# A change to a kernel

A Trainium2 kernel in Tile for eight cores. Each change is traced through the code before it is run; then its result is given, and at the end why.

## The inputs

From the reference program:

~~~python
D_MODEL = 2048
BATCH = 1
SEQ = 512
DEPTH = 1
HEAD_DIM = 128
HEADS_PER_GROUP = 4
ATTN_GROUPS = ((128, 1), (512, 4), (2048, 16))
N_ATTN_HEADS = HEADS_PER_GROUP * len(ATTN_GROUPS)
ATTN_OUT_WIDTH = HEADS_PER_GROUP * HEAD_DIM
HQ = N_ATTN_HEADS * HEAD_DIM
SSM_WIDTH = D_MODEL // 2
SSM_GROUP = 16
SSM_GROUPS = SSM_WIDTH // SSM_GROUP
SSM_STATE = 64
D_FF = -(-8 * D_MODEL // (3 * 256)) * 256
IN_SIZES = (HQ, HQ, HQ, SSM_WIDTH, D_MODEL, D_MODEL)
IN_WIDTH = sum(IN_SIZES)
IN_SPLITS = tuple(int(i) for i in np.cumsum(IN_SIZES)[:-1])
EPS = 1e-6
DT_MIN = 1e-3
DT_MAX = 1e-1
kernel_name = 'hybrid_dilated_attn_s5_gated'
_drawn_inputs = setup_float32
def setup_float32(seed: int = 0) -> dict:
    key = jax.random.key(0)
    ks = jax.random.split(key, 24)
    def nrm(k, shape, scale):
        return jax.random.normal(k, shape, jnp.float32) * scale
    def gain(k, n):
        return 1.0 + 0.02 * jax.random.normal(k, (DEPTH, n), jnp.float32)
    g, p, c = SSM_GROUPS, SSM_STATE, SSM_GROUP
    return {
        'x': nrm(ks[0], (BATCH, SEQ, D_MODEL), 1.0),
        'norm_mix_pre': gain(ks[1], D_MODEL),
        'w_in': nrm(ks[2], (DEPTH, D_MODEL, IN_WIDTH), D_MODEL ** -0.5),
        'w_attn_up': nrm(ks[3], (DEPTH, ATTN_OUT_WIDTH, D_MODEL), ATTN_OUT_WIDTH ** -0.5),
        'ssm_a_re': -0.5 + 0.01 * jax.random.normal(ks[4], (DEPTH, g, p), jnp.float32),
        'ssm_a_im': jnp.pi * jnp.arange(p, dtype=jnp.float32)[None, None, :] + 0.01 * jax.random.normal(ks[5], (DEPTH, g, p), jnp.float32),
        'ssm_log_dt': jax.random.uniform(ks[6], (DEPTH, g), jnp.float32, math.log(DT_MIN), math.log(DT_MAX)),
        'ssm_b_re': nrm(ks[7], (DEPTH, g, p, c), (2 * c) ** -0.5),
        'ssm_b_im': nrm(ks[8], (DEPTH, g, p, c), (2 * c) ** -0.5),
        'ssm_c_re': nrm(ks[9], (DEPTH, g, c, p), (2 * p) ** -0.5 * 4.0),
        'ssm_c_im': nrm(ks[10], (DEPTH, g, c, p), (2 * p) ** -0.5 * 4.0),
        'ssm_d': nrm(ks[11], (DEPTH, SSM_WIDTH), 1.0),
        'w_glu_v': nrm(ks[12], (DEPTH, SSM_WIDTH, D_MODEL), SSM_WIDTH ** -0.5),
        'w_glu_g': nrm(ks[13], (DEPTH, SSM_WIDTH, D_MODEL), SSM_WIDTH ** -0.5),
        'w_out': nrm(ks[14], (DEPTH, D_MODEL, D_MODEL), D_MODEL ** -0.5),
        'norm_mix_post': gain(ks[15], D_MODEL),
        'norm_ffn_pre': gain(ks[16], D_MODEL),
        'w_ffn_gate': nrm(ks[17], (DEPTH, D_MODEL, D_FF), D_MODEL ** -0.5),
        'w_ffn_up': nrm(ks[18], (DEPTH, D_MODEL, D_FF), D_MODEL ** -0.5),
        'w_ffn_down': nrm(ks[19], (DEPTH, D_FF, D_MODEL), D_FF ** -0.5),
        'norm_ffn_post': gain(ks[20], D_MODEL),
    }
def setup_float32(seed=0):
    import zlib
    import numpy as np
    out = dict(_drawn_inputs(seed))
    spreads = {}
    factors = {'ssm_a_re': 8.0, 'norm_mix_post': 3.352, 'norm_ffn_pre': 3.499, 'norm_ffn_post': 4.975}
    for name, (base, spread) in spreads.items():
        noise = np.random.default_rng([zlib.crc32(name.encode()), seed]).standard_normal(out[name].shape)
        drawn = base * np.exp(spread * noise) if base else spread * noise
        out[name] = __import__('jax').numpy.asarray(drawn.astype(out[name].dtype))
    for name, factor in factors.items():
        out[name] = (out[name] * factor).astype(out[name].dtype)
    return out
def setup_inputs():
    return {k: jnp.asarray(v).astype(jnp.bfloat16) for k, v in setup_float32(0).items()}
~~~

## The kernel

This version passes the check below. Parts that the changes do not touch are left out, as marked.

~~~python
import math
import concourse.bass as bass
from concourse import mybir
BF = mybir.dt.bfloat16
F32 = mybir.dt.float32
I32 = mybir.dt.int32
ALU = mybir.AluOpType
AF = mybir.ActivationFunctionType
AX = mybir.AxisListType
CORES = ("core_a", "core_b", "hbm")
GROUPS = [list(range(8))]
EPS = 1e-6
NEG = -1.0e30
ROUND = 12582912.0
def input_shard_spec():
    col = (None, None, CORES)
    return {
        "w_attn_up": col,
        "w_glu_v": col,
        "w_glu_g": col,
        "w_out": col,
        "w_ffn_gate": col,
# ... lines 23 to 34 left out
def bc(ap, pos, n):
    shape = list(ap.shape)
    return ap.unsqueeze(pos).broadcast_to(shape[:pos] + [n] + shape[pos:])
def kernel(tc, ins, outs):
    nc = tc.nc
    V, A, G, T, S = nc.vector, nc.scalar, nc.gpsimd, nc.tensor, nc.sync
    out = outs[0]
    pid_s = S.partition_id()
    pid_v = V.partition_id()
    pid_g = G.partition_id()
    def rows(w):
        return w[0].rearrange("(k p) n -> p k n", p=128)
    def mm(o, l, r, st, sp):
        T.matmul(o, lhsT=l, rhs=r, start=st, stop=sp, skip_group_check=True)
# ... lines 49 to 53 left out
    ):
        def acc(name):
            return accp.tile([128, 512], F32, name=name, tag="acc")
        def aux(name, dtype=F32):
            return auxp.tile([128, 512 if dtype == F32 else 1024], dtype, name=name, tag="aux")
        ident = cp.tile([128, 128], BF, name="ident")
        identf = cp.tile([128, 128], F32, name="identf")
        onesf = cp.tile([128, 128], F32, name="onesf")
        onesb = cp.tile([128, 1], BF, name="onesb")
        nhalf = cp.tile([128, 4], F32, name="nhalf")
        V.memset(identf[:], 0.0)
        G.affine_select(out=identf[:], in_=identf[:], pattern=[[-1, 128]], compare_op=ALU.not_equal,
                        fill=1.0, base=0, channel_multiplier=1)
        V.tensor_copy(out=ident[:], in_=identf[:])
# ... lines 68 to 70 left out
        def at(shape, off, name, dtype=BF):
            return mp.tile(shape, dtype, name=name, offset=off)
        O_XG, O_X16, O_QK, O_W8, O_W4 = 16384, 32768, 57344, 81920, 90112
        O_WUP, O_GL, O_ATT, O_TA, O_C = 94208, 96256, 104448, 108544, 112640
        CH = 5632
        xT = at([128, 16, 512], 0, "xT")
# ... lines 77 to 86 left out
        att_all = at([128, 8, 256], O_ATT, "att_all")
        ta = at([128, 2, 512], O_TA, "ta")
        ts_ = at([128, 2, 512], O_TA + 2048, "ts_")
        xown_f = cp.tile([128, 2, 512], BF, name="xown_f")
        xgo = cp.tile([128, 2, 512], BF, name="xgo")
        y_own = cp.tile([128, 512], BF, name="y_own")
        att_own = cp.tile([128, 256], BF, name="att_own")
        gna = cp.tile([16, 128], BF, name="gna")
        gns = cp.tile([34, 128], BF, name="gns")
        gT = cp.tile([128, 64], F32, name="gT")
        gg = cp.tile([128, 16], F32, name="gg")
        gsq = cp.tile([128, 2, 3], BF, name="gsq")
        gfs = cp.tile([128, 256], F32, name="gfs")
        gfp = cp.tile([128, 256], BF, name="gfp")
        ssq = cp.tile([128, 4], F32, name="ssq")
        r_ct = cp.tile([128, 4], F32, name="r_ct")
        rb = cp.tile([128, 512], F32, name="rb")
        x2tok = cp.tile([128, 4, 256], BF, name="x2tok")
        with tc.sbuf_pool(name="ph1", bufs=1) as p1:
# ... lines 106 to 108 left out
            ar1 = p1.tile([8, 2, 64], BF, name="ar1")
            arow = p1.tile([8, 2, 2, 64], BF, name="arow")
            lrow = p1.tile([8, 1], BF, name="lrow")
            Bt = p1.tile([128, 2, 4, 16], BF, name="Bt")
            cr1 = p1.tile([128, 2, 64], BF, name="cr1")
            crow = p1.tile([128, 2, 2, 64], BF, name="crow")
            drow = p1.tile([128, 1], BF, name="drow")
            def load_x(i):
                S.dma_start(out=x_tok[:, :, i * 512:(i + 1) * 512], in_=xs[:, :, i * 512:(i + 1) * 512])
            def norm_rows(nm):
                return ins[nm][0].rearrange("(k p) -> k p", p=128)
            load_x(0)
            A.dma_start(out=gna[:], in_=norm_rows("norm_mix_pre"))
# ... lines 122 to 126 left out
            def load_ga(i):
                S.dma_start(out=wga[:, 4 * i:4 * i + 4, :], in_=wv_in[:, 4 * i:4 * i + 4, bass.ds(5632 + pid_s * 256, 256)])
# ... lines 129 to 141 left out
            S.dma_start(out=gns[32:34, :], in_=ins["norm_mix_post"][0, bass.ds(pid_s * 256, 256)].rearrange("(k p) -> k p", p=128))
            def head(t, base):
                return wv_in[:, :, bass.ds(base + h_s * 128, 128)]
            S.dma_start(out=wk[0][:], in_=head(0, 1536))
# ... lines 146 to 153 left out
            wgs = at([128, 16, 256], O_W8, "wgs")
            S.dma_start(out=wgs[:], in_=wv_in[:, :, bass.ds(7680 + pid_s * 256, 256)])
            S.dma_start(out=wup[:], in_=rows(ins["w_attn_up"]))
            S.dma_start(out=wgv, in_=rows(ins["w_glu_v"]))
            S.dma_start(out=wgg, in_=rows(ins["w_glu_g"]))
            S.dma_start(out=gfp[:], in_=ins["norm_ffn_post"][0].partition_broadcast(128))
            Zb = p1.tile([128, 8, 2, 4, 32], BF, name="Zb")
            WC = p1.tile([128, 2, 9, 4, 32], BF, name="WC")
            KD = p1.tile([128, 8, 128], BF, name="KD")
            G.memset(Zb[:], 0.0)
            G.memset(WC[:], 0.0)
            G.memset(KD[:], 0.0)
            gpa = aux("gpa", BF)
            T.transpose(gpa[:, 0:16], gna[:], ident[0:16, 0:16])
            V.tensor_copy(out=gT[:, 0:16], in_=gpa[:, 0:16])
            cid = p1.tile([128, 2, 8], I32, name="cid")
            cidf = p1.tile([128, 2, 8], F32, name="cidf")
            hp = p1.tile([128, 2], F32, name="hp")
            G.iota(cid[:, 0, :], pattern=[[1, 4], [0, 2]], base=0, channel_multiplier=0)
            G.iota(cid[:, 1, :], pattern=[[0, 4], [1, 2]], base=0, channel_multiplier=0)
            V.tensor_copy(out=cidf[:], in_=cid[:])
            V.tensor_copy(out=hp[:], in_=cidf[:, :, bass.ds(pid_v, 1)].rearrange("p a b -> p (a b)"))
            par_v = pid_v % 2
            par_g = pid_g % 2
            def f4(name, *shape):
                return p1.tile([128] + list(shape), F32, name=name)
            def w4(name, *shape, dtype=F32):
                return p1.tile([128] + list(shape), dtype, name=name, tag="t2k", bufs=6)
            lrowb = p1.tile([8, 128], BF, name="lrowb")
# ... lines 183 to 189 left out
            for ri in range(2):
                T.transpose(pps[:, 128 + ri * 128:256 + ri * 128], crow[:, ri].rearrange("g d p -> g (d p)"), ident[:])
            prm = f4("prm", 3, 4)
            Cs = f4("Cs", 2, 4, 16)
            pv3 = pps[:, 0:24].rearrange("p (t q s) -> p t q s", t=3, s=2)
            cv = pps[:, 128:384].rearrange("p (r q s c) -> p r q s c", r=2, q=4, s=2)
            for s in range(2):
                h0 = slice(s * 64, s * 64 + 64)
                V.tensor_copy(out=prm[h0], in_=pv3[h0, :, :, s])
                for ri in range(2):
                    V.tensor_copy(out=Cs[h0, ri], in_=cv[h0, ri, :, s, :])
# ... lines 201 to 206 left out
            kki = p1.tile([128, 4, 9], I32, name="kki")
            kkf = f4("kkf", 4, 9)
            nni = p1.tile([128, 4, 64], I32, name="nni")
# ... lines 210 to 237 left out
            sqj = p1.tile([128, 512], BF, name="sqj")
            sst = p1.tile([128, 4, 4], F32, name="sst")
            g0, g1, ups = acc("gap"), acc("gap"), acc("ups")
            def ga_mm(kb):
                for k in range(4 * kb, 4 * kb + 4):
                    for j, p in ((0, g0), (1, g1)):
                        mm(p[:], wga[:, k, j * 128:(j + 1) * 128], xg[:, k, :], k == 0, k == 15)
# ... lines 245 to 277 left out
            dg = p1.tile([128, 4, 128], F32, name="dg", tag="t2k", bufs=6)
# ... lines 279 to 283 left out
            rb_own = p1.tile([128, 256], F32, name="rb_own")
            r_own = p1.tile([128, 2], F32, name="r_own")
# ... lines 286 to 319 left out
            V.tensor_tensor(out=Bb[:, 1], in0=b1[:], in1=b2[:], op=ALU.add)
            nCs = f4("nCs", 2, 4, 16)
            V.tensor_scalar(out=nCs[:], in0=Cs[:], scalar1=-1.0, scalar2=None, op0=ALU.mult)
            gps = aux("gps", BF)
            T.transpose(gps[:, 0:34], gns[:], ident[0:34, 0:34])
            V.tensor_copy(out=gT[:, 16:50], in_=gps[:, 0:34])
            V.tensor_tensor(out=gg[:], in0=gT[:, 16:32], in1=gT[:, 32:48], op=ALU.mult)
            V.memset(gsq[:], 1.0)
            g2 = cp.tile([128, 2], F32, name="g2")
            V.tensor_tensor(out=g2[:], in0=gT[:, 48:50], in1=gT[:, 48:50], op=ALU.mult)
            V.tensor_copy(out=gsq[:, :, 1], in_=g2[:])
            V.tensor_tensor(out=gsq[:, :, 2], in0=g2[:], in1=gsq[:, :, 1], op=ALU.subtract)
            sl = p1.tile([128, 3], F32, name="sl")
            c23 = -math.log(2.0) * 8.0 / 12.0
            for g in range(3):
                V.tensor_scalar(out=sl[:, g:g + 1], in0=hp[:, 0:1], scalar1=c23, scalar2=c23 * (4 * g + 1),
                                op0=ALU.mult, op1=ALU.add)
            A.activation(out=sl[:], in_=sl[:], func=AF.Exp)
            V.tensor_scalar(out=sl[:], in0=sl[:], scalar1=-1.0, scalar2=None, op0=ALU.mult)
            pmask = p1.tile([128, 4], F32, name="pmask")
            G.memset(pmask[:], 0.0)
            for q in range(4):
                G.memset(pmask[q * 32:(q + 1) * 32, q:q + 1], 1.0)
            d0i = w4("d0i", 512, dtype=I32)
            d1i = p1.tile([128, 128], I32, name="d1i")
            d0 = w4("d0", 512)
            d1 = f4("d1", 128)
            G.iota(d0i[:], pattern=[[-1, 2], [-2, 2], [-4, 128]], base=0, channel_multiplier=4)
            G.iota(d1i[:], pattern=[[-4, 128]], base=0, channel_multiplier=4)
            V.tensor_copy(out=d0[:], in_=d0i[:])
            V.tensor_copy(out=d1[:], in_=d1i[:])
            bias = f4("bias", 2, 768)
            e0, e1 = w4("e0", 512), w4("e1", 512)
            for t in range(2):
                V.tensor_scalar(out=e0[:], in0=d0[:], scalar1=hp[:, 1:2], scalar2=2.0 * t, op0=ALU.add, op1=ALU.add)
                V.scalar_tensor_tensor(out=e1[:], in0=e0[:], scalar=-128.0, in1=e0[:], op0=ALU.add, op1=ALU.mult)
                V.tensor_scalar(out=e1[:], in0=e1[:], scalar1=0.5, scalar2=NEG, op0=ALU.is_gt, op1=ALU.mult)
                V.scalar_tensor_tensor(out=bias[:, t, 0:512], in0=e0[:], scalar=sl[:, 0:1], in1=e1[:], op0=ALU.mult, op1=ALU.add)
            m1, m2 = f4("m1", 128), f4("m2", 128)
            d1m = p1.tile([128, 128], I32, name="d1m")
            V.tensor_scalar(out=m1[:], in0=d1[:], scalar1=-0.5, scalar2=NEG, op0=ALU.is_lt, op1=ALU.mult)
            V.scalar_tensor_tensor(out=bias[:, 0, 512:640], in0=d1[:], scalar=sl[:, 1:2], in1=m1[:], op0=ALU.mult, op1=ALU.add)
            V.tensor_scalar(out=d1m[:], in0=d1i[:], scalar1=15, scalar2=None, op0=ALU.bitwise_and)
            V.tensor_scalar(out=m2[:], in0=d1m[:], scalar1=0.5, scalar2=NEG, op0=ALU.is_gt, op1=ALU.mult)
            V.tensor_tensor(out=m2[:], in0=m2[:], in1=m1[:], op=ALU.add)
            V.scalar_tensor_tensor(out=bias[:, 0, 640:768], in0=d1[:], scalar=sl[:, 2:3], in1=m2[:], op0=ALU.mult, op1=ALU.add)
            G.tensor_copy(out=bias[:, 1, 512:768], in_=bias[:, 0, 512:768])
            V.tensor_copy(out=xown_f[:], in_=xT[:, bass.ds(pid_v * 2, 2), :])
            for j in range(2):
                V.tensor_scalar(out=xgo[:, j, :], in0=xown_f[:, j, :], scalar1=gT[:, 48 + j:49 + j], scalar2=None, op0=ALU.mult)
            drf = f4("drf", 1)
            V.tensor_copy(out=drf[:], in_=drow[:])
            QT = p1.tile([128, 3, 256], BF, name="QT")
            KT0 = p1.tile([128, 512], BF, name="KT0")
            KT12 = p1.tile([128, 2, 256], BF, name="KT12")
            V0 = p1.tile([128, 4, 128], BF, name="V0")
            V12 = p1.tile([128, 2, 256], BF, name="V12")
            u_t = p1.tile([128, 512], BF, name="u_t")
            WBT = p1.tile([128, 8, 2, 128], BF, name="WBT")
            y_all = at([128, 8, 512], O_QK + 8192, "y_all")
            def proj(w, nm):
                p = acc(nm)
                for k in range(16):
                    mm(p[:], w[:, k, :], xg[:, k, :], k == 0, k == 15)
                return p
            def gate_out(p, dst):
                gtmp = p1.tile([128, 512], F32, name="gtmp", bufs=2)
                V.tensor_tensor(out=gtmp[:], in0=p[:], in1=rb[:], op=ALU.mult)
                A.activation(out=dst, in_=gtmp[:], func=AF.Tanh, scale=0.5)
            def own(w, nm):
                p = acc(nm)
                for k in range(16):
                    mm(p[:, 0:256], w[:, k, :], x_own[:, k, :], k == 0, k == 15)
                return p
            def own_out(p, dst):
                V.tensor_tensor(out=dst, in0=p[:, 0:256], in1=rb_own[:], op=ALU.mult)
            def powers(which, ri):
                n = 8 if which == "B" else 9
                src = Bb if which == "B" else (Cs if ri == 0 else nCs)
                q1, q2 = w4("q1", 4, 9, 16), w4("q2", 4, 9, 16)
                La, Lb = (Lre, Lim) if ri == 0 else (Lim, Lre)
                G.tensor_tensor(out=q1[:, :, 0:n], in0=bc(La[:, :, 0:n], 3, 16), in1=bc(src[:, 0], 2, n), op=ALU.mult)
                last = G.tensor_tensor(out=q2[:, :, 0:n], in0=bc(Lb[:, :, 0:n], 3, 16), in1=bc(src[:, 1], 2, n), op=ALU.mult)
                for s in range(2):
                    h0 = slice(s * 64, s * 64 + 64)
                    c0 = slice(s * 16, s * 16 + 16)
                    o = Zb[h0, :, ri, :, c0] if which == "B" else WC[h0, ri, :, :, c0]
                    V.tensor_tensor(out=o, in0=q1[h0, :, 0:n].rearrange("p q k c -> p k q c"),
                                    in1=q2[h0, :, 0:n].rearrange("p q k c -> p k q c"),
                                    op=ALU.subtract if ri == 0 else ALU.add)
                return last
            cc_ = tc.collective(replica_groups=GROUPS, shared_outs=[y_all[:], att_all[:]], sems=2)
            with cc_ as cc, tc.manual_schedule(engines=ordered):
# ... lines 413 to 418 left out
                for q in range(4):
                    V.tensor_scalar(out=u4[:, q, :], in0=u_t[:], scalar1=pmask[:, q:q + 1], scalar2=None, op0=ALU.mult)
                powers("B", 1)
                gate_out(g1, ta[:, 1, :])
# ... lines 423 to 426 left out
                for hb in range(2):
                    zp = aux("zp", BF)
                    for kk in range(4):
                        for ri in range(2):
                            i = kk * 2 + ri
                            T.transpose(zp[:, i * 128:(i + 1) * 128],
                                        Zb[:, hb * 4 + kk, ri].rearrange("p q c -> p (q c)"), ident[:])
                    A.activation(out=WBT[:, hb * 4:hb * 4 + 4], in_=zp[:].rearrange("p (k r m) -> p k r m", k=4, r=2), func=AF.Copy)
                own_out(q0, QT[:, 0, :])
                k1 = own(wk[1], "k1p")
                last_q = powers("C", 1)
                kp = aux("kp")
                for q in range(4):
                    for ri in range(2):
                        mm(kp[q * 32:(q + 1) * 32, 0:256], Zb[:, 0, ri, q, :], WC[:, ri, 0:8, q, :], ri == 0, ri == 1)
                own_out(k1, KT12[:, 0, :])
                vps = aux("vps")
# ... lines 444 to 448 left out
                for q in range(4):
                    h0 = slice(q * 32, q * 32 + 32)
                    V.tensor_copy(out=KD[h0, :, q * 32:q * 32 + 32], in_=kp[h0, 0:256].rearrange("p (k c) -> p k c", k=8))
                V.scalar_tensor_tensor(out=KD[:, 0, :], in0=identf[:], scalar=drf[:, 0:1], in1=KD[:, 0, :], op0=ALU.mult, op1=ALU.add)
                k2 = own(wk[2], "k2p")
                z1, z2, zz = w4("z1", 2, 4, 64), w4("z2", 2, 4, 64), w4("zz", 2, 4, 64)
                V.tensor_tensor(out=z1[:], in0=vv, in1=cc2[:], op=ALU.mult)
                V.tensor_tensor(out=z2[:, 0], in0=vv[:, 1], in1=ssn, op=ALU.mult)
# ... lines 457 to 465 left out
                Sx = p1.tile([128, 2, 4, 65], BF, name="Sx")
# ... lines 467 to 487 left out
                for t in range(2):
# ... lines 489 to 491 left out
                    mx = p1.tile([128, 1], F32, name="mx", bufs=2)
                    V.tensor_reduce(out=mx[:], in_=s_[:], axis=AX.X, op=ALU.max, negate=True)
                    P_ = p1.tile([128, 768], BF, name="P_", bufs=2)
                    sm = p1.tile([128, 1], F32, name="sm", bufs=2)
# ... lines 496 to 513 left out
                inc = cc.remote_dma_broadcast_einops(y_all[:], y_own[:], remote_sem=cc.sems[0], repeat="R p f -> S p R f")
                cc.wait_inc(cc.sems[0], inc, acquire=[y_all[:]])
                v12 = acc("v12p")
                for t in range(2):
# ... lines 518 to 521 left out
                for t in range(2):
# ... lines 523 to 525 left out
                    PT = p1.tile([128, 768], BF, name="PT", bufs=2)
# ... lines 527 to 533 left out
                for t in range(2):
                    for j in range(6):
                        vl = V0[:, j, :] if j < 4 else V12[:, t, (j - 4) * 128:(j - 3) * 128]
                        mm(ops_[:, t * 128:(t + 1) * 128], vl, PTs[t][:, j * 128:(j + 1) * 128], j == 0, j == 5)
                V.tensor_copy(out=att_own[:], in_=ops_[:, 0:256])
                inc = cc.remote_dma_broadcast_einops(att_all[:], att_own[:], remote_sem=cc.sems[1], repeat="R p f -> S p R f")
                cc.wait_inc(cc.sems[1], inc, acquire=[att_all[:]])
                for k in range(8, 16):
                    mm(s0[:], wgs[:, k, 0:128], xg[:, k, :], False, k == 15)
                gate_out(s0, ts_[:, 0, :])
                gate_out(proj(wgs[:, :, 128:256], "gsp"), ts_[:, 1, :])
            for k in range(16):
                sx = G.tensor_scalar(out=xT[:, k, :], in0=xT[:, k, :], scalar1=gT[:, 32 + k:33 + k], scalar2=0.0, op0=ALU.mult, op1=ALU.add)
                tc.add_manual_dep(sx.ins, last_q.ins.name, mybir.DependencyInfo(mybir.DependencyClass.NoSync, mybir.DependencyReason.DATA), reason="order")
        with tc.sbuf_pool(name="ph2", bufs=1, reuse_waits="tile") as p2:
            wout = at([128, 16, 256], O_QK, "wout")
            wdh = at([128, 4, 256], O_X16 + 4 * CH, "wdh")
            dn = ins["w_ffn_down"][0].rearrange("(r f) n -> r f n", r=8)
            chunks = []
            for i, off in enumerate((O_C, O_C + CH, O_X16, O_X16 + CH, O_X16 + 2 * CH, O_X16 + 3 * CH, O_QK + 16384, O_XG)):
                chunks.append(at([128, 2, 1408], off, "wc%d" % i))
            def wgt(k):
                return chunks[k // 2][:, k % 2, 0:640]
            def wut(k):
                return chunks[k // 2][:, k % 2, 768:1408]
            def wht(k):
                return chunks[k // 2][:, k % 2, 640:768]
            def load_chunk(i, dep=None):
                t = chunks[i]
                if dep is not None:
                    for c in (0, 704, 768):
                        V.tensor_copy(out=t[0:1, 0, c:c + 1], in_=dep)
                for c, n, nm, o in ((0, 704, "w_ffn_gate", 0), (704, 64, "w_ffn_up", 640), (768, 640, "w_ffn_up", 0)):
                    S.dma_start(out=t[:, :, c:c + n], in_=rows(ins[nm])[:, 2 * i:2 * i + 2, o:o + n])
# ... lines 568 to 574 left out
            mg_all = [p2.tile([128, 8, 2, 256], BF, name="mg_all%d" % h, tag="hB%d" % h) for h in range(2)]
            m_all = [p2.tile([128, 8, 2, 256], BF, name="m_all%d" % h, tag="m%d" % h) for h in range(2)]
            st_all = [p2.tile([128, 8, 8], F32, name="st_all%d" % h) for h in range(2)]
            fs_all = [p2.tile([128, 8, 1], F32, name="fs_all%d" % h) for h in range(4)]
            orow = out[0].rearrange("(i r) d -> r i d", r=4)
            def bcast(cc, i, dst, src, pat):
                inc = cc.remote_dma_broadcast_einops(dst, src, remote_sem=cc.sems[i], repeat=pat)
                cc.wait_inc(cc.sems[i], inc, acquire=[dst])
            def rsqrt(dst, src, mul):
                V.tensor_scalar(out=dst, in0=src, scalar1=EPS / mul, scalar2=None, op0=ALU.add)
                G.tensor_tensor(out=dst, in0=dst, in1=nhalf[:, 0:dst.shape[-1]], op=ALU.pow)
# ... lines 586 to 589 left out
            def stage_glu(h):
# ... lines 591 to 596 left out
                tg = p2.tile([128, 512], BF, name="tg", bufs=2)
                A.activation(out=tg[:], in_=pgt[:], func=AF.Tanh, scale=0.5)
                s1 = p2.tile([128, 2, 256], F32, name="s1") if h else at([128, 2, 256], O_QK + 16384 + CH, "s1_0", F32)
# ... lines 600 to 602 left out
            def stage_c(cc, h):
                hs = slice(h * 256, (h + 1) * 256)
                mg = p2.tile([128, 2, 256], BF, name="mg", bufs=2)
# ... lines 606 to 615 left out
            def d_mm(h, j, ks):
                if pms[h][j] is None:
                    pms[h][j] = acc("pm")
                for k in ks:
                    mm(pms[h][j][:, 0:256], wout[:, k, j * 128:(j + 1) * 128], mg_all[h][:, k // 2, k % 2, :], k == 0, k == 15)
            sqs = [None, None]
            def d_out(cc, h, j, sem):
                if j == 0:
                    m_own[h] = p2.tile([128, 2, 256], BF, name="mo", bufs=2)
                    sqs[h] = at([128, 2, 2, 256], (O_ATT, O_GL)[h], "sq3_%d" % h)
                hs = slice(h * 256, (h + 1) * 256)
                pj = pms[h][j][:, 0:256]
                V.tensor_copy(out=m_own[h][:, j], in_=pj)
                A.activation(out=sqs[h][:, 0, j], in_=pj, func=AF.Square)
                V.tensor_tensor(out=sqs[h][:, 1, j], in0=m_own[h][:, j], in1=xgo[:, j, hs], op=ALU.mult)
                if sem is not None:
                    bcast(cc, sem, m_all[h][:, :, j, :], m_own[h][:, j], "R p f -> S p R f")
            sps = [None, None]
            def d_sum(h, j):
                if sps[h] is None:
                    sps[h] = aux("sp")
                for t in range(2):
                    ts = slice(t * 128, (t + 1) * 128)
                    mm(sps[h][:, t * 4:t * 4 + 3], sqs[h][:, 0, j, ts], gsq[:, j, 0:3], j == 0 and t == 0, j == 1)
                    mm(sps[h][:, t * 4 + 3:t * 4 + 4], sqs[h][:, 1, j, ts], gsq[:, j, 0:1], False, j == 1)
            def d_stat(cc, h, sem):
                st = p2.tile([128, 8], F32, name="st", bufs=2)
                V.tensor_copy(out=st[:], in_=sps[h][:, 0:8])
                bcast(cc, sem, st_all[h][:], st[:], "R p f -> S p R f")
# ... lines 645 to 648 left out
            def diag(src, nm):
                d = p2.tile([128, 2, 128], F32, name="d" + nm, tag="dsp", bufs=2)
                for t in range(2):
                    V.tensor_scalar(out=d[:, t, :], in0=identf[:], scalar1=src[:, t:t + 1], scalar2=S1, op0=ALU.mult, op1=ALU.mult)
                return d
            def spread(d, nm):
                p = aux("p" + nm)
                mm(p[:, 0:256], onesf[:], d[:].rearrange("p a b -> p (a b)"), True, True)
                return p
            def e_r1(h):
                tots[h] = p2.tile([128, 2, 4], F32, name="tot", bufs=2)
                V.tensor_reduce(out=tots[h][:].rearrange("p a b -> p (a b)"), in_=st_all[h][:].rearrange("p r f -> p f r"), axis=AX.X, op=ALU.add)
                rrs[h] = p2.tile([128, 2, 2], F32, name="rr", bufs=2)
                rsqrt(rrs[h][:, 0, :], tots[h][:, :, 0], 0.25 / 2048)
                rb1s[h] = spread(diag(rrs[h][:, 0, :], "r1"), "r1")
            def e_h2(h, *ks):
                hs = slice(h * 256, (h + 1) * 256)
                tks = []
                for k in ks:
                    tk = p2.tile([128, 256], BF, name="tk", bufs=4)
                    V.scalar_tensor_tensor(out=tk[:], in0=m_all[h][:, k // 2, k % 2, :], scalar=gg[:, k:k + 1], in1=rb1s[h][:, 0:256], op0=ALU.mult, op1=ALU.mult)
                    tks.append(tk)
                for k, tk in zip(ks, tks):
                    V.tensor_tensor(out=h2s[h][:, k, :], in0=tk[:], in1=xT[:, k, hs], op=ALU.add)
            def e_r2(h):
                tot, rr = tots[h], rrs[h]
                e1_ = p2.tile([128, 2], F32, name="e1_", bufs=2)
                V.tensor_tensor(out=e1_[:], in0=tot[:, :, 1], in1=tot[:, :, 2], op=ALU.add)
                V.scalar_tensor_tensor(out=e1_[:], in0=e1_[:], scalar=S1, in1=rr[:, 0, :], op0=ALU.mult, op1=ALU.mult)
                V.scalar_tensor_tensor(out=e1_[:], in0=tot[:, :, 3], scalar=2.0, in1=e1_[:], op0=ALU.mult, op1=ALU.add)
                V.scalar_tensor_tensor(out=e1_[:], in0=e1_[:], scalar=S1, in1=rr[:, 0, :], op0=ALU.mult, op1=ALU.mult)
                V.tensor_tensor(out=e1_[:], in0=e1_[:], in1=ssq[:, 2 * h:2 * h + 2], op=ALU.add)
                rsqrt(rr[:, 1, :], e1_[:], 1.0 / 2048)
            def e_r2b(h):
                p = spread(diag(rrs[h][:, 1, :], "r2"), "r2")
                o = p2.tile([128, 256], F32, name="or2", bufs=2)
                A.activation(out=o[:], in_=p[:, 0:256], func=AF.Copy)
                rb2[h] = o
            def e_own(h):
                hs = slice(h * 256, (h + 1) * 256)
                x2o = p2.tile([128, 2, 256], BF, name="x2o", bufs=1)
                for j in range(2):
                    t3 = p2.tile([128, 256], F32, name="t3", tag="w1k", bufs=3)
                    V.scalar_tensor_tensor(out=t3[:], in0=m_own[h][:, j, :], scalar=gT[:, 48 + j:49 + j], in1=rb1s[h][:, 0:256], op0=ALU.mult, op1=ALU.mult)
                    V.tensor_tensor(out=x2o[:, j, :], in0=t3[:], in1=xown_f[:, j, hs], op=ALU.add)
                tp = aux("x2p", BF)
                for t in range(2):
                    for j in range(2):
                        T.transpose(tp[:, t * 256 + j * 128:t * 256 + (j + 1) * 128], x2o[:, j, t * 128:(t + 1) * 128], ident[:])
                A.activation(out=x2tok[:, 2 * h:2 * h + 2, :].rearrange("p a b -> p (a b)"), in_=tp[:, 0:512], func=AF.Copy)
            def new_h2(h):
                h2s[h] = at([128, 16, 256], (O_XG + 8192, O_W8)[h], "h2_%d" % h)
            fps = [None, None]
            def ffn_first(h, k):
                if fps[h] is None:
                    fps[h] = [acc("fp"), acc("fp"), acc("fp")]
                p0, p1_, ph = fps[h]
                h2 = h2s[h]
                first, last = k == korder[0], k == korder[15]
                mm(ph[:, 0:256], wht(k), h2[:, k, :], first, last)
                for i, p in ((0, p0), (1, p1_)):
                    for a, w in ((0, wgt), (1, wut)):
                        mm(p[:, a * 256:(a + 1) * 256], w(k)[:, i * 128:(i + 1) * 128], h2[:, k, :], first and a == 0, last)
            def ffn(cc, h, base):
                h2 = h2s[h]
                r2b = rb2[h]
                hidH = p2.tile([64, 256], BF, name="hidH", bufs=2)
                hidA = p2.tile([128, 2, 256], BF, name="hidA", bufs=2)
                hidB = p2.tile([128, 3, 256], BF, name="hidB", bufs=2)
                def act(tu, up, dst, n):
                    th = p2.tile([128, 256], BF, name="th", bufs=3)
                    A.activation(out=th[0:n], in_=tu, func=AF.Tanh, scale=0.5)
                    hv = p2.tile([128, 256], BF, name="hv", bufs=3)
                    V.scalar_tensor_tensor(out=hv[0:n], in0=th[0:n], scalar=1.0, in1=tu, op0=ALU.add, op1=ALU.mult)
                    V.tensor_tensor(out=dst, in0=hv[0:n], in1=up, op=ALU.mult)
                def pair_out(ps, dst):
                    tu = p2.tile([128, 2, 256], BF, name="tu", bufs=3)
                    V.tensor_tensor(out=tu[:], in0=ps[:].rearrange("p (a f) -> p a f", a=2), in1=bc(r2b[:], 1, 2), op=ALU.mult)
                    act(tu[:, 0], tu[:, 1], dst, 128)
                p0, p1_, ph = fps[h]
                tg = p2.tile([64, 256], BF, name="tgh", bufs=2)
                tu_ = p2.tile([64, 256], BF, name="tuh", bufs=2)
                V.tensor_tensor(out=tg[:], in0=ph[0:64, 0:256], in1=r2b[0:64], op=ALU.mult)
                V.tensor_tensor(out=tu_[:], in0=ph[64:128, 0:256], in1=r2b[64:128], op=ALU.mult)
                act(tg[:], tu_[:], hidH[:], 64)
                bcast(cc, base, hH[:, h], hidH[:], "R p f -> S p R f")
                if h == 0:
                    for i in range(2):
                        V.tensor_copy(out=wdB[0:1, i, 0, 0:1], in_=hidH[0:1, 0:1])
                    for r in (6, 7):
                        load_down(r, wdB[:, r - 6])
                for s in range(2):
                    S.dma_start(out=hh[h][s * 64:(s + 1) * 64], in_=hH[:, h, s::2, :])
                pair_out(p0, hidA[:, 0])
                pair_out(p1_, hidA[:, 1])
                bcast(cc, base + 1, hA[h][:], hidA[:], "R p i f -> S p R i f")
                for i in range(2, 5):
                    p = acc("fp")
                    for a, w in ((0, wgt), (1, wut)):
                        for k in range(16):
                            mm(p[:, a * 256:(a + 1) * 256], w(k)[:, i * 128:(i + 1) * 128], h2[:, k, :], k == 0, k == 15)
                    pair_out(p, hidB[:, i - 2])
                bcast(cc, base + 2, hB[h][:], hidB[:], "R p i f -> S p R i f")
            wds = []
            V.tensor_scalar(out=gfs[:], in0=gfp[:], scalar1=math.sqrt(2048.0), scalar2=None, op0=ALU.mult)
            def wdr(r):
                return wds[0][0][:, r] if r < 6 else wds[0][1][:, r - 6]
            def down(cc, h, t, base):
                ct = 2 * h + t
                tt = slice(t * 128, (t + 1) * 128)
                p = acc("dp")
                n = 0
                for r in range(8):
                    for i in range(2):
                        mm(p[:, 0:256], hA[h][:, r, i, tt], wdr(r)[:, i, :], n == 0, False)
                        n += 1
                for j in range(4):
                    mm(p[:, 0:256], hh[h][:, j, tt], wdh[:, j, :], False, False)
                for r in range(8):
                    for i in range(3):
                        mm(p[:, 0:256], hB[h][:, r, i, tt], wdr(r)[:, 2 + i, :], False, r == 7 and i == 2)
                fs = p2.tile([128, 1], F32, name="fs", bufs=2)
                fj = p2.tile([128, 256], BF, name="fj", bufs=1)
                A.activation(out=fj[:], in_=p[:, 0:256], func=AF.Square, accum_out=fs[:])
                bcast(cc, base, fs_all[ct][:], fs[:], "R p f -> S p R f")
                f1 = p2.tile([128, 256], F32, name="f1", tag="w1k", bufs=3)
                V.tensor_tensor(out=f1[:], in0=p[:, 0:256], in1=gfs[:], op=ALU.mult)
                return f1
            def finish(cc, ct, f1, *sems):
                r3 = p2.tile([128, 2], F32, name="r3", bufs=2)
                V.tensor_reduce(out=r3[:, 0:1], in_=fs_all[ct][:].rearrange("p r f -> p (r f)"), axis=AX.X, op=ALU.add)
                rsqrt(r3[:, 1:2], r3[:, 0:1], 0.25 / 2048)
                fo = p2.tile([128, 256], BF, name="fo", bufs=2)
                V.scalar_tensor_tensor(out=fo[:], in0=f1[:], scalar=r3[:, 1:2], in1=x2tok[:, ct, :], op0=ALU.mult, op1=ALU.add)
                emit(cc, ct, sems, fo)
            def emit(cc, ct, sems, fo):
                r4 = 2 * (ct & 1) + (ct >> 1)
                n = 128 // len(sems)
                for i, sem in enumerate(sems):
                    ps = slice(i * n, (i + 1) * n)
                    dst = fo_all[ct][ps]
                    bcast(cc, sem, dst, fo[ps], "R p f -> S p R f")
                    S.dma_start(out=orow[r4, ps], in_=dst.rearrange("p r f -> p (r f)"))
            new_h2(0)
            with tc.collective(replica_groups=GROUPS, sems=8,
                               shared_outs=[t[:] for t in mg_all + m_all + st_all]) as cc:
                with tc.manual_schedule(engines=ordered | {mybir.EngineType.Pool}):
# ... lines 796 to 833 left out
                    e_own(0)
            hA = [at([128, 8, 2, 256], o, "hA%d" % h) for h, o in ((0, O_QK + 8192),)]
            hA.append(p2.tile([128, 8, 2, 256], BF, name="hA1", tag="hB1"))
            hB = [p2.tile([128, 8, 3, 256], BF, name="hB0", tag="hB0"), at([128, 8, 3, 256], O_WUP, "hB1")]
            hH = p2.tile([64, 2, 8, 256], BF, name="hH", tag="m0")
            hh = [at([128, 4, 256], O_TA + 2048 * h, "hh%d" % h) for h in range(2)]
            fo_all = [p2.tile([128, 8, 256], BF, name="fo_all0", tag="m1")]
            tail = ordered | {mybir.EngineType.Pool}
            wdB = at([128, 2, 5, 256], O_QK, "wdB")
            def load_down(r, t):
                S.dma_start(out=t, in_=dn[r, 0:640].rearrange("(i p) n -> p i n", p=128))
            with tc.collective(replica_groups=GROUPS, sems=8,
                               shared_outs=[t[:] for t in [hH] + hA + hB + [fs_all[0], fo_all[0]]]) as cc:
# ... lines 847 to 861 left out
                with tc.manual_schedule(engines=tail):
                    finish(cc, 0, down(cc, 0, 0, 6), 7)
            fo_all += [at([128, 8, 256], O_X16 + i * 4096, "fo_all%d" % i) for i in range(1, 4)]
            with tc.collective(replica_groups=GROUPS, sems=7,
                               shared_outs=[t[:] for t in fs_all[1:] + fo_all[1:]]) as cc:
                with tc.manual_schedule(engines=tail):
                    finish(cc, 1, down(cc, 0, 1, 0), 1)
                    finish(cc, 2, down(cc, 1, 0, 2), 3)
                    finish(cc, 3, down(cc, 1, 1, 4), 5, 6)
~~~

## The check

Each version is built for the chip and then run in the instruction-level simulator with its race detector on. The run must end, and the outputs must be finite and agree with the reference within bounds. A version can fail by a data race, a semaphore race, a deadlock, NaN or inf, wrong values, a read of memory that it has not written, or a refusal by the build. The simulator fills memory that was never written with NaN and refuses most reads of bytes that still belong to an earlier tile. Tile gives a tile its slot at its first write; tiles of one tag take their slots in the order in which the code first writes them, while other ready work may be reordered; a deadlock over slots is found when the kernel is built.

## Change 1, to the kernel above

~~~diff
--- before.py
+++ after.py
@@ -332,10 +332,10 @@
             sl = p1.tile([128, 3], F32, name="sl")
             c23 = -math.log(2.0) * 8.0 / 12.0
             for g in range(3):
-                V.tensor_scalar(out=sl[:, g:g + 1], in0=hp[:, 0:1], scalar1=c23, scalar2=c23 * (4 * g + 1),
+                G.tensor_scalar(out=sl[:, g:g + 1], in0=hp[:, 0:1], scalar1=c23, scalar2=c23 * (4 * g + 1),
                                 op0=ALU.mult, op1=ALU.add)
             A.activation(out=sl[:], in_=sl[:], func=AF.Exp)
-            V.tensor_scalar(out=sl[:], in0=sl[:], scalar1=-1.0, scalar2=None, op0=ALU.mult)
+            G.tensor_scalar(out=sl[:], in0=sl[:], scalar1=-1.0, scalar2=None, op0=ALU.mult)
             pmask = p1.tile([128, 4], F32, name="pmask")
             G.memset(pmask[:], 0.0)
             for q in range(4):
@@ -346,27 +346,24 @@
             d1 = f4("d1", 128)
             G.iota(d0i[:], pattern=[[-1, 2], [-2, 2], [-4, 128]], base=0, channel_multiplier=4)
             G.iota(d1i[:], pattern=[[-4, 128]], base=0, channel_multiplier=4)
-            V.tensor_copy(out=d0[:], in_=d0i[:])
-            V.tensor_copy(out=d1[:], in_=d1i[:])
+            G.tensor_copy(out=d0[:], in_=d0i[:])
+            G.tensor_copy(out=d1[:], in_=d1i[:])
             bias = f4("bias", 2, 768)
             e0, e1 = w4("e0", 512), w4("e1", 512)
             for t in range(2):
-                V.tensor_scalar(out=e0[:], in0=d0[:], scalar1=hp[:, 1:2], scalar2=2.0 * t, op0=ALU.add, op1=ALU.add)
-                V.scalar_tensor_tensor(out=e1[:], in0=e0[:], scalar=-128.0, in1=e0[:], op0=ALU.add, op1=ALU.mult)
-                V.tensor_scalar(out=e1[:], in0=e1[:], scalar1=0.5, scalar2=NEG, op0=ALU.is_gt, op1=ALU.mult)
-                V.scalar_tensor_tensor(out=bias[:, t, 0:512], in0=e0[:], scalar=sl[:, 0:1], in1=e1[:], op0=ALU.mult, op1=ALU.add)
+                G.tensor_scalar(out=e0[:], in0=d0[:], scalar1=hp[:, 1:2], scalar2=2.0 * t, op0=ALU.add, op1=ALU.add)
+                G.scalar_tensor_tensor(out=e1[:], in0=e0[:], scalar=-128.0, in1=e0[:], op0=ALU.add, op1=ALU.mult)
+                G.tensor_scalar(out=e1[:], in0=e1[:], scalar1=0.5, scalar2=NEG, op0=ALU.is_gt, op1=ALU.mult)
+                G.scalar_tensor_tensor(out=bias[:, t, 0:512], in0=e0[:], scalar=sl[:, 0:1], in1=e1[:], op0=ALU.mult, op1=ALU.add)
             m1, m2 = f4("m1", 128), f4("m2", 128)
             d1m = p1.tile([128, 128], I32, name="d1m")
-            V.tensor_scalar(out=m1[:], in0=d1[:], scalar1=-0.5, scalar2=NEG, op0=ALU.is_lt, op1=ALU.mult)
-            V.scalar_tensor_tensor(out=bias[:, 0, 512:640], in0=d1[:], scalar=sl[:, 1:2], in1=m1[:], op0=ALU.mult, op1=ALU.add)
-            V.tensor_scalar(out=d1m[:], in0=d1i[:], scalar1=15, scalar2=None, op0=ALU.bitwise_and)
-            V.tensor_scalar(out=m2[:], in0=d1m[:], scalar1=0.5, scalar2=NEG, op0=ALU.is_gt, op1=ALU.mult)
-            V.tensor_tensor(out=m2[:], in0=m2[:], in1=m1[:], op=ALU.add)
-            V.scalar_tensor_tensor(out=bias[:, 0, 640:768], in0=d1[:], scalar=sl[:, 2:3], in1=m2[:], op0=ALU.mult, op1=ALU.add)
+            G.tensor_scalar(out=m1[:], in0=d1[:], scalar1=-0.5, scalar2=NEG, op0=ALU.is_lt, op1=ALU.mult)
+            G.scalar_tensor_tensor(out=bias[:, 0, 512:640], in0=d1[:], scalar=sl[:, 1:2], in1=m1[:], op0=ALU.mult, op1=ALU.add)
+            G.tensor_scalar(out=d1m[:], in0=d1i[:], scalar1=15, scalar2=None, op0=ALU.bitwise_and)
+            G.tensor_scalar(out=m2[:], in0=d1m[:], scalar1=0.5, scalar2=NEG, op0=ALU.is_gt, op1=ALU.mult)
+            G.tensor_tensor(out=m2[:], in0=m2[:], in1=m1[:], op=ALU.add)
+            G.scalar_tensor_tensor(out=bias[:, 0, 640:768], in0=d1[:], scalar=sl[:, 2:3], in1=m2[:], op0=ALU.mult, op1=ALU.add)
             G.tensor_copy(out=bias[:, 1, 512:768], in_=bias[:, 0, 512:768])
-            V.tensor_copy(out=xown_f[:], in_=xT[:, bass.ds(pid_v * 2, 2), :])
-            for j in range(2):
-                V.tensor_scalar(out=xgo[:, j, :], in0=xown_f[:, j, :], scalar1=gT[:, 48 + j:49 + j], scalar2=None, op0=ALU.mult)
             drf = f4("drf", 1)
             V.tensor_copy(out=drf[:], in_=drow[:])
             QT = p1.tile([128, 3, 256], BF, name="QT")
@@ -408,7 +405,7 @@
                                     in1=q2[h0, :, 0:n].rearrange("p q k c -> p k q c"),
                                     op=ALU.subtract if ri == 0 else ALU.add)
                 return last
-            cc_ = tc.collective(replica_groups=GROUPS, shared_outs=[y_all[:], att_all[:]], sems=2)
+            cc_ = tc.collective(replica_groups=GROUPS, shared_outs=[y_all[:], att_all[:]], sems=24)
             with cc_ as cc, tc.manual_schedule(engines=ordered):
                 V.tensor_tensor(out=u_t[:].rearrange("c (i b p) -> c p b i", b=2, p=2),
                                 in0=ups[:].rearrange("c (p b i) -> c p b i", p=2, b=2),
@@ -448,7 +445,7 @@
                         mm(vv[:, ri], WBT[:, 7 - j, ri, :], u4v[:, j], j == 0, j == 7)
                 for q in range(4):
                     h0 = slice(q * 32, q * 32 + 32)
-                    V.tensor_copy(out=KD[h0, :, q * 32:q * 32 + 32], in_=kp[h0, 0:256].rearrange("p (k c) -> p k c", k=8))
+                    A.activation(out=KD[h0, :, q * 32:q * 32 + 32], in_=kp[h0, 0:256].rearrange("p (k c) -> p k c", k=8), func=AF.Copy)
                 V.scalar_tensor_tensor(out=KD[:, 0, :], in0=identf[:], scalar=drf[:, 0:1], in1=KD[:, 0, :], op0=ALU.mult, op1=ALU.add)
                 k2 = own(wk[2], "k2p")
                 z1, z2, zz = w4("z1", 2, 4, 64), w4("z2", 2, 4, 64), w4("zz", 2, 4, 64)
@@ -542,6 +539,9 @@
                     mm(s0[:], wgs[:, k, 0:128], xg[:, k, :], False, k == 15)
                 gate_out(s0, ts_[:, 0, :])
                 gate_out(proj(wgs[:, :, 128:256], "gsp"), ts_[:, 1, :])
+            G.tensor_copy(out=xown_f[:], in_=xT[:, bass.ds(pid_g * 2, 2), :])
+            for j in range(2):
+                G.tensor_scalar(out=xgo[:, j, :], in0=xown_f[:, j, :], scalar1=gT[:, 48 + j:49 + j], scalar2=0.0, op0=ALU.mult, op1=ALU.add)
             for k in range(16):
                 sx = G.tensor_scalar(out=xT[:, k, :], in0=xT[:, k, :], scalar1=gT[:, 32 + k:33 + k], scalar2=0.0, op0=ALU.mult, op1=ALU.add)
                 tc.add_manual_dep(sx.ins, last_q.ins.name, mybir.DependencyInfo(mybir.DependencyClass.NoSync, mybir.DependencyReason.DATA), reason="order")
@@ -837,13 +837,12 @@
             hB = [p2.tile([128, 8, 3, 256], BF, name="hB0", tag="hB0"), at([128, 8, 3, 256], O_WUP, "hB1")]
             hH = p2.tile([64, 2, 8, 256], BF, name="hH", tag="m0")
             hh = [at([128, 4, 256], O_TA + 2048 * h, "hh%d" % h) for h in range(2)]
-            fo_all = [p2.tile([128, 8, 256], BF, name="fo_all0", tag="m1")]
             tail = ordered | {mybir.EngineType.Pool}
             wdB = at([128, 2, 5, 256], O_QK, "wdB")
             def load_down(r, t):
                 S.dma_start(out=t, in_=dn[r, 0:640].rearrange("(i p) n -> p i n", p=128))
-            with tc.collective(replica_groups=GROUPS, sems=8,
-                               shared_outs=[t[:] for t in [hH] + hA + hB + [fs_all[0], fo_all[0]]]) as cc:
+            with tc.collective(replica_groups=GROUPS, sems=6,
+                               shared_outs=[t[:] for t in [hH] + hA + hB]) as cc:
                 new_h2(1)
                 e_r1(1)
                 e_r2(1)
@@ -859,12 +858,10 @@
                 for k in korder:
                     ffn_first(1, k)
                 ffn(cc, 1, 3)
+            fo_all = [at([128, 8, 256], O_X16 + i * 4096, "fo_all%d" % i) for i in range(4)]
+            with tc.collective(replica_groups=GROUPS, sems=9, stream="tail",
+                               shared_outs=[t[:] for t in fs_all + fo_all]) as cc:
                 with tc.manual_schedule(engines=tail):
-                    finish(cc, 0, down(cc, 0, 0, 6), 7)
-            fo_all += [at([128, 8, 256], O_X16 + i * 4096, "fo_all%d" % i) for i in range(1, 4)]
-            with tc.collective(replica_groups=GROUPS, sems=7,
-                               shared_outs=[t[:] for t in fs_all[1:] + fo_all[1:]]) as cc:
-                with tc.manual_schedule(engines=tail):
-                    finish(cc, 1, down(cc, 0, 1, 0), 1)
-                    finish(cc, 2, down(cc, 1, 0, 2), 3)
-                    finish(cc, 3, down(cc, 1, 1, 4), 5, 6)
+                    for ct in range(4):
+                        f1 = down(cc, ct // 2, ct % 2, 2 * ct)
+                        finish(cc, ct, f1, *((2 * ct + 1,) if ct < 3 else (7, 8)))
~~~

### Trace

1. Hunks in order.
 - H1: the `sl` slope arithmetic goes from V to G; the Exp stays on A.
 - H2: the `d0`, `d1`, `e0`, `e1`, `m1`, `d1m`, `m2` and `bias` arithmetic goes from V to G (tag `t2k` for `d0i`, `d0`, `e0`, `e1`). The `xown_f`/`xgo` block leaves this place.
 - H3: first collective, `sems=2` becomes `sems=24`.
 - H4: the `KD` copies out of PSUM tile `kp` go from V to A.
 - H5: `xown_f`/`xgo` reappear on G after the first collective, before the in-place scaling of `xT`, indexed by `pid_g`.
 - H6: `fo_all0` with tag `m1` goes away; the FFN collective has 6 sems and shares `hH`, `hA`, `hB`.
 - H7: one tail collective, `sems=9, stream="tail"`, shares four `fs_all` and four `fo_all` at `O_X16 + i*4096`; a loop runs `ct` 0 to 3.

2. H1 order. `G.tensor_scalar(out=sl[:, g:g + 1], in0=hp[:, 0:1] ...)` runs for columns 0, 1 and 2, with scalar2 = c23·1, c23·5 and c23·9. A then takes Exp over `sl`, and G negates it. `hp` is written by V before that. The chain G to A to G crosses engines, and Tile derives each wait from tile accesses. The values match the old ones: same operands, same operators. Every operand is SBUF fp32, so the Trainium skill's rule that GPSIMD cannot reach PSUM is not touched.

3. H2 order between Pool cores. Can a Pool instruction read what another Q7 core is still writing? The skill warns that consecutive Pool instructions are no barrier between cores, but core k serves partitions 16k to 16k+15 of every instruction. Here `d0i`, `d0`, `e0`, `e1` and `bias` all span partitions 0 to 127 at the same start, so each core reads only its own rows. The hazard of that warning does not arise.

4. H2 operands. `e0` takes `hp[:, 1:2]` as pointer scalar and 2.0·t as immediate. For t=0, e0 = d0 + hp; for t=1, two more. `e1 = (e0-128)*e0`, then is_gt 0.5 times NEG, then `bias[:, t, 0:512] = e0*sl0 + e1`. The shapes are 512 wide throughout. Pointer scalars on G already occur in the printed `G.tensor_scalar(... scalar1=gT[:, 32 + k:33 + k] ...)`. `G.scalar_tensor_tensor` is new on this engine in the printed code, and the skill states no bar against it.

5. `d1m`: `G.tensor_scalar(out=d1m[:], in0=d1i[:], scalar1=15, scalar2=None, op0=ALU.bitwise_and)` on int32. Is a bitwise operation legal on Pool? The skill describes raw-bit mode for the Vector engine and says nothing for or against it on GPSIMD. If accepted, 4·(p−j) & 15 yields an exact small integer, and is_gt 0.5 reads it converted. A build refusal here stays a residual risk that no printed line settles.

6. `t2k` slots, six of them. Printed tiles near here are `dg`, `d0i`, `d0`, `e0`, `e1`, then four pairs `q1`, `q2`, then `z1`, `z2`, `zz`. `d0i` is last read by the G copy to `d0`; `d0`, `e0` and `e1` are last read at t=1 on G. The later `q1`/`q2` are first written on G too, so those releases precede them in the code order of the same engine. Could G wait on a V tile that waits on G? The last readers of `q1` and `q2` are the V ops of the same `powers` call. No cycle is seen among printed lines; parts of lines 210 to 319, with the tiles in them, are left out.

7. Does the first phase get `bias` in time? The scores in lines 489 to 491 are left out, but `bias` is written before the collective in code order, including `G.tensor_copy(out=bias[:, 1, 512:768], in_=bias[:, 0, 512:768])`, which follows both G writes of `bias[:, 0, 512:768]`. Any V reader waits through Tile.

8. H3. `cc.sems[0]` and `cc.sems[1]` are the only printed uses; the other 22 are idle. Totals asked for: 24+8+6+9 = 47 against 2+8+8+7 = 25 before. With Tile's 27 the sum is 74, below the 256 on the core, of which some are reserved. Runtime reservations are not counted in the skill's text.

9. H4. For q=0, A reads `kp[0:32, 0:256]` (256 fp32 in one bank) as 8×32 and writes `KD[0:32, :, 0:32]`; for q=3, partitions 96 to 127. ScalarE may read PSUM and write bf16 to SBUF. `kp` is written by eight matmuls, two per quadrant, all earlier. The following `V.scalar_tensor_tensor(out=KD[:, 0, :] ...)` reads and writes KD after A, a tracked RAW across engines. Can fixed order on A and V cycle? A needs PE's `kp` and G's `KD` memset; both are earlier in code and neither needs a later V instruction. Bank conflict with V: no printed V instruction reads `kp` any more.

10. H5. Who reads `xown_f` and `xgo`? Outside the moved block itself, printed readers are `d_out` (`xgo[:, j, hs]`) and `e_own` (`xown_f[:, j, hs]`), both in phase 2, after the new writes. `x_own` in `own` is another name. `gT[:, 48:50]` is filled by the `gps` copy of columns 16 to 49.

11. Does the copy see unscaled `xT`? The copy reads blocks 2·pid and 2·pid+1, then the loop over k overwrites all 16 blocks. Code order is copy, then scale, a WAR that Tile tracks over the `xT` tile; core 0 takes blocks 0 and 1, core 7 blocks 14 and 15. `add_manual_dep` concerns only the scaling. `scalar2=0.0` with add leaves xgo's value as before.

12. H6 and H7 semaphores. FFN uses base 0 (0 to 2) and base 3 (3 to 5): six exactly. Tail: ct=0 uses 0 and 1; ct=1 uses 2 and 3; ct=2 uses 4 and 5; ct=3 uses 6, then 7 and 8. All nine are distinct, one broadcast and one wait each. For ct=3 the two halves are partitions 0 to 63 and 64 to 127. No semaphore serves two increments.

13. Memory of `fo_all`: 8·256·2 = 4096 bytes each, so 32768 to 49152. New against before is 32768 to 36864, which lies in chunk 2 (32768 to 38400), the rest touching chunks 2 to 4. Can a peer write while this core's `ffn(cc, 1, 3)` still reads chunk 2? The tiles are named in `shared_outs` of a collective opened after those reads in code order, so their acquisition depends on the overlapped chunk's release; the old `fo_all1` at 36864 also lay over chunk 2. `wdB` (57344 to 62464), `hA0` (65536 on) and `hB1` (94208 on) do not meet this range. Where `wds[0][0]` lies is left out: its 15360 bytes could not fit between 32768 and the old `fo_all1` at 36864.

14. `stream="tail"` separates the collective from the earlier ones. Does `down` read finished data? `hA`, `hB` and `hH` are covered by `cc.wait_inc(..., acquire=[dst])` in the FFN collective, and `hh` by its own DMA, so the reads are ordered after arrival. `fs_all[ct]` and `fo_all[ct]` are read after their own waits. Removing `fo_all0` from tag `m1` only lightens that tag. How the builder implements separate streams is not printed.

15. Weighing. No printed line gives a stale read, a reused semaphore or an unordered write. The riskiest new access is the remote write into `fo_all[0]` over chunk 2, closed by `shared_outs=[t[:] for t in fs_all + fo_all]` opened after `ffn(cc, 1, 3)`. The remaining doubts are a refusal of the int32 `bitwise_and` on Pool and, behind it, the new stream. The forecast is a pass.

Verdict before the run: it passes the check (chance of passing: 70 in 100).

### Result

The version was refused by the build.

~~~text
ValueError: I-531: Engine Pool is invalid for TensorScalarPtr instruction. Must be DVE. A scalar_tensor_tensor runs only on the Vector engine (DVE), and the compiler refuses the program. Use nc.vector.scalar_tensor_tensor
~~~

## Trying a fix

The build names one instruction form: a `scalar_tensor_tensor` on engine Pool, reported as "I-531 ... TensorScalarPtr ... Must be DVE". Change 1 turned four such calls from `V` to `G`: `e1 = (e0 - 128) * e0`, and the three that write `bias[:, t, 0:512]`, `bias[:, 0, 512:640]` and `bias[:, 0, 640:768]`. The message does not say which of the four it met; all four are refused alike. Step 4 saw that the form was new on this engine and took it as legal. No order of events is involved. A repair can issue each of the four where the form exists, which is the Vector engine, with the same operands. Only these four lines return to `V`; the `tensor_scalar`, `tensor_tensor` and `tensor_copy` calls stay on `G`. No other printed `G.scalar_tensor_tensor` occurs.

~~~diff
--- before.py
+++ after.py
@@ -353,15 +353,15 @@
             for t in range(2):
                 G.tensor_scalar(out=e0[:], in0=d0[:], scalar1=hp[:, 1:2], scalar2=2.0 * t, op0=ALU.add, op1=ALU.add)
-                G.scalar_tensor_tensor(out=e1[:], in0=e0[:], scalar=-128.0, in1=e0[:], op0=ALU.add, op1=ALU.mult)
+                V.scalar_tensor_tensor(out=e1[:], in0=e0[:], scalar=-128.0, in1=e0[:], op0=ALU.add, op1=ALU.mult)
                 G.tensor_scalar(out=e1[:], in0=e1[:], scalar1=0.5, scalar2=NEG, op0=ALU.is_gt, op1=ALU.mult)
-                G.scalar_tensor_tensor(out=bias[:, t, 0:512], in0=e0[:], scalar=sl[:, 0:1], in1=e1[:], op0=ALU.mult, op1=ALU.add)
+                V.scalar_tensor_tensor(out=bias[:, t, 0:512], in0=e0[:], scalar=sl[:, 0:1], in1=e1[:], op0=ALU.mult, op1=ALU.add)
             m1, m2 = f4("m1", 128), f4("m2", 128)
             d1m = p1.tile([128, 128], I32, name="d1m")
             G.tensor_scalar(out=m1[:], in0=d1[:], scalar1=-0.5, scalar2=NEG, op0=ALU.is_lt, op1=ALU.mult)
-            G.scalar_tensor_tensor(out=bias[:, 0, 512:640], in0=d1[:], scalar=sl[:, 1:2], in1=m1[:], op0=ALU.mult, op1=ALU.add)
+            V.scalar_tensor_tensor(out=bias[:, 0, 512:640], in0=d1[:], scalar=sl[:, 1:2], in1=m1[:], op0=ALU.mult, op1=ALU.add)
             G.tensor_scalar(out=d1m[:], in0=d1i[:], scalar1=15, scalar2=None, op0=ALU.bitwise_and)
             G.tensor_scalar(out=m2[:], in0=d1m[:], scalar1=0.5, scalar2=NEG, op0=ALU.is_gt, op1=ALU.mult)
             G.tensor_tensor(out=m2[:], in0=m2[:], in1=m1[:], op=ALU.add)
-            G.scalar_tensor_tensor(out=bias[:, 0, 640:768], in0=d1[:], scalar=sl[:, 2:3], in1=m2[:], op0=ALU.mult, op1=ALU.add)
+            V.scalar_tensor_tensor(out=bias[:, 0, 640:768], in0=d1[:], scalar=sl[:, 2:3], in1=m2[:], op0=ALU.mult, op1=ALU.add)
             G.tensor_copy(out=bias[:, 1, 512:768], in_=bias[:, 0, 512:768])
             drf = f4("drf", 1)
~~~

The four calls now stand as in the passing kernel, so this refusal goes. Their operands arrive from Pool, and Tile derives the waits both ways; no tile or slot is added, so the `t2k` count is unchanged. The refusal may have hidden others: the int32 `bitwise_and` on Pool is the likeliest, then the `tail` stream. Those doubts weigh almost as much as the cure. Chance of passing: 54 in 100.

The patched version was refused by the build.

~~~text
AssertionError: tensor_scalar on nc.gpsimd: op0=bitwise_and and op1=bypass must each be one of bypass, add, subtract, mult, max, min, is_equal, is_gt, is_ge, is_le, is_lt, the Pool engine's TENSOR_SCALAR op set (neuron-cc: NCC_IXCG966 "Instruction engine check failed (Pool)"; a bit-vector op pair is a Vector-engine-only form there, NCC_IBIR766). not_equal and the bit-vector ops run on nc.vector.tensor_scalar; divide, pow, mod and abs_max on neither engine's tensor_scalar
~~~

### A second try, on top of the first

The first refusal is gone; the message now names another fault that it hid. It says that `tensor_scalar` on `nc.gpsimd` got "op0=bitwise_and and op1=bypass": `bypass` is in the Pool engine's op set, `bitwise_and` is not. The only printed bit operation is `G.tensor_scalar(out=d1m[:], in0=d1i[:], scalar1=15, scalar2=None, op0=ALU.bitwise_and)`, which change 1 turned from `V` to `G`; its absent second operator is the `bypass`. Step 5 had left this refusal open. A repair has to issue the mask on the Vector engine, where the message places bit-vector ops. Every other operator that the change gave to `G.tensor_scalar` is `mult`, `add`, `is_gt` or `is_lt`, all on the printed list, so this one line returns to `V`.

~~~diff
--- before.py
+++ after.py
@@ -360,5 +360,5 @@
             G.tensor_scalar(out=m1[:], in0=d1[:], scalar1=-0.5, scalar2=NEG, op0=ALU.is_lt, op1=ALU.mult)
             V.scalar_tensor_tensor(out=bias[:, 0, 512:640], in0=d1[:], scalar=sl[:, 1:2], in1=m1[:], op0=ALU.mult, op1=ALU.add)
-            G.tensor_scalar(out=d1m[:], in0=d1i[:], scalar1=15, scalar2=None, op0=ALU.bitwise_and)
+            V.tensor_scalar(out=d1m[:], in0=d1i[:], scalar1=15, scalar2=None, op0=ALU.bitwise_and)
             G.tensor_scalar(out=m2[:], in0=d1m[:], scalar1=0.5, scalar2=NEG, op0=ALU.is_gt, op1=ALU.mult)
             G.tensor_tensor(out=m2[:], in0=m2[:], in1=m1[:], op=ALU.add)
~~~

The line is again the one that passed before, reading `d1i` after the Pool `iota` and feeding the Pool `is_gt` through a tracked dependency. The operator list in the message admits the rest of the moved `tensor_scalar` calls. No tile, slot or semaphore is added. What remains is the tail collective on its own stream, with `fo_all0` over chunk 2, and slot order in `t2k`. Neither shows a fault in the printed lines. Chance of passing: 70 in 100.

The patched version passed the check.

The run confirms both repairs for the check; the patched version was not run on a chip. The two refusals are cured, since the five lines now issue instruction forms that the Vector engine has. That gives up the Pool placement of these lines. For the four fused ones, a `G.tensor_scalar` followed by a `G.tensor_tensor` might have kept it, which no run tested. The other moved lines and the tail collective passed together, none tested alone.

## Why change 1 failed

Legality on Pool goes, among other things, by instruction kind and, within `tensor_scalar`, by operator. Both rules come from the build's messages: the fused two-input form exists only on the Vector engine, and bit-vector operators are outside the Pool set. Neither message names a shape, a dtype or an order of events as the fault. Before the change all five lines stood on `V`, which kept them legal.

On a chip. The build refuses this version, so no program exists and nothing reaches a chip.

The trace in hindsight. Step 4 went wrong. It noticed that "`G.scalar_tensor_tensor` is new on this engine in the printed code", then took the form as legal with no line or rule that allowed it. The precedent it cited, `G.tensor_scalar` with `gT[:, 32 + k:33 + k]`, covers another instruction. Every `scalar_tensor_tensor` printed in the passing kernel is on `V`, including those in `e_h2`, `e_r2` and `finish`, while `G` carries `tensor_scalar`, `tensor_tensor` and `tensor_copy`. That pattern marked the move as unproved.

Step 5 asked the right question about `bitwise_and`, and the first try's run answered it with a refusal. Step 15 named that risk but still forecast a pass. The `stream="tail"` doubt did not come true: the patched version keeps the stream and passes the check.

Step 13's argument on `wds[0][0]` is unsound: a 15360-byte tile starting below 32768 could end before 36864, so not fitting between them proves no separation.

To carry over. When instructions move from Vector to Pool, check each instruction kind and each operator for legality there: a `tensor_scalar` with a pointer scalar already on `G` says nothing about `scalar_tensor_tensor`, nor about `bitwise_and` inside a `tensor_scalar`; the build accepts both only on Vector.
